# A change to a kernel

A Trainium2 kernel in Tile for eight cores. Each change is traced through the code before it is run; then its result is given, and at the end why.

## The inputs

From the reference program:

~~~python
D_MODEL = 2048
BATCH = 1
SEQ = 512
DEPTH = 1
CTX_LEN = 256
GRID_W = 64
HEAD_DIM = 128
DA_HEADS = 8
DA_HALF = HEAD_DIM // 2
MLA_HEADS = 8
MLA_NOPE = 128
MLA_ROPE = 64
MLA_V = 128
Q_RANK = 384
KV_RANK = 256
ROPE_DIM = 64
ROPE_BASE = 10000.0
D_FF = 5632
CONV_W = 3
N_MOD = 6
EPS = 1e-6
Q_BLOCK = 128
DA_WIDTH = DA_HEADS * HEAD_DIM
MLA_WIDTH = MLA_HEADS * MLA_V
MIX_WIDTH = DA_WIDTH + MLA_WIDTH
MLA_QK = MLA_NOPE + MLA_ROPE
IN_WIDTH = 3 * DA_WIDTH + Q_RANK + KV_RANK + MLA_ROPE
DA_SCALE = 1.0 / math.sqrt(DA_HALF)
MLA_SCALE = 1.0 / math.sqrt(MLA_QK)
kernel_name = "hybrid_diffattn_mla_convffn_dit_layer"
_drawn_inputs = setup_float32
def setup_float32(seed: int = 0) -> dict:
    key = jax.random.key(0)
    ks = jax.random.split(key, 24)
    f32 = jnp.float32
    def nrm(k, shape, fan_in, gain=1.0):
        return (gain * fan_in ** -0.5) * jax.random.normal(k, shape, f32)
    def gain(k, shape):
        return 1.0 + 0.05 * jax.random.normal(k, shape, f32)
    L = DEPTH
    return {
        "x": jax.random.normal(ks[0], (BATCH, SEQ, D_MODEL), f32),
        "c": jax.random.normal(ks[1], (BATCH, D_MODEL), f32),
        "ctx": jax.random.normal(ks[2], (BATCH, CTX_LEN, D_MODEL), f32),
        "c_ctx": jax.random.normal(ks[3], (D_MODEL,), f32),
        "w_ada": nrm(ks[4], (L, D_MODEL, N_MOD * D_MODEL), D_MODEL, 0.5),
        "b_ada": 0.02 * jax.random.normal(ks[5], (L, N_MOD * D_MODEL), f32),
        "norm1_w": gain(ks[6], (L, D_MODEL)),
        "w_in": nrm(ks[7], (L, D_MODEL, IN_WIDTH), D_MODEL),
        "q_norm_w": gain(ks[8], (L, Q_RANK)),
        "kv_norm_w": gain(ks[9], (L, KV_RANK)),
        "w_uq": nrm(ks[10], (L, Q_RANK, MLA_HEADS * MLA_QK), Q_RANK),
        "w_ukv": nrm(ks[11], (L, KV_RANK, MLA_HEADS * (MLA_NOPE + MLA_V)), KV_RANK),
        "lambda_q1": 0.1 * jax.random.normal(ks[12], (L, DA_HALF), f32),
        "lambda_k1": 0.1 * jax.random.normal(ks[13], (L, DA_HALF), f32),
        "lambda_q2": 0.1 * jax.random.normal(ks[14], (L, DA_HALF), f32),
        "lambda_k2": 0.1 * jax.random.normal(ks[15], (L, DA_HALF), f32),
        "subln_w": gain(ks[16], (L, HEAD_DIM)),
        "w_o": nrm(ks[17], (L, MIX_WIDTH, D_MODEL), MIX_WIDTH),
        "norm2_w": gain(ks[18], (L, D_MODEL)),
        "w_up": nrm(ks[19], (L, D_MODEL, 2 * D_FF), D_MODEL),
        "conv_w": nrm(ks[20], (L, CONV_W, D_FF), CONV_W),
        "conv_b": 0.02 * jax.random.normal(ks[21], (L, D_FF), f32),
        "w_down": nrm(ks[22], (L, D_FF, D_MODEL), D_FF),
        "final_w": gain(ks[23], (D_MODEL,)),
    }
def setup_float32(seed=0):
    import zlib
    import numpy as np
    out = dict(_drawn_inputs(seed))
    spreads = {}
    factors = {'norm1_w': 8.0,
     'q_norm_w': 8.0,
     'kv_norm_w': 8.0,
     'w_uq': 3.329,
     'lambda_q1': 7.862,
     'lambda_k1': 3.184,
     'lambda_q2': 64.0,
     'lambda_k2': 7.039,
     'subln_w': 6.104,
     'norm2_w': 3.615,
     'conv_b': 8.0}
    for name, (base, spread) in spreads.items():
        noise = np.random.default_rng([zlib.crc32(name.encode()), seed]).standard_normal(out[name].shape)
        drawn = base * np.exp(spread * noise) if base else spread * noise
        out[name] = __import__('jax').numpy.asarray(drawn.astype(out[name].dtype))
    for name, factor in factors.items():
        out[name] = (out[name] * factor).astype(out[name].dtype)
    return out
def setup_inputs():
    return {k: jnp.asarray(v).astype(jnp.bfloat16) for k, v in setup_float32(0).items()}
~~~

## The kernel

This version passes the check below. Parts that the changes do not touch are left out, as marked.

~~~python
import math
import numpy as np
import concourse.bass as bass
from concourse import mybir
from concourse.masks import make_identity
AF = mybir.ActivationFunctionType
ALU = mybir.AluOpType
AX = mybir.AxisListType
ET = mybir.EngineType
BF = mybir.dt.bfloat16
F32 = mybir.dt.float32
F16 = mybir.dt.float16
GROUPS = [list(range(8))]
W8 = ("core_a", "core_b", "hbm")
D = 2048
KC = 16
EPS = 1e-6
FF = 704
LAMBDA_INIT = 0.8 - 0.6 * math.exp(0.0)
DA_SCALE = 1.0 / 8.0
# ... lines 21 to 45 left out
def kernel(tc, ins, outs):
# ... lines 47 to 49 left out
    cst_d = nc.inline_tensor(np.ascontiguousarray(_rope_tables()).astype(np.float16), name="k_const_tables")
# ... lines 51 to 58 left out
    ):
        def psA(shape, dt=F32, name="pA"):
            return ps.tile(shape, dt, name=name, tag="A", bufs=4)
        def psS(shape, dt=F32, name="pS"):
            return ps.tile(shape, dt, name=name, tag="S", bufs=2)
# ... lines 64 to 67 left out
        def send(cc, i, dst, src, pat, mode="repeat", **kw):
            red = mode == "reduce"
            inc = cc.remote_dma_broadcast_einops(dst, src, remote_sem=cc.sems[i], **{mode: pat}, **kw)
            cc.wait_inc(cc.sems[i], inc, acquire=[dst], acquire_for_writing=[src] if red else [])
# ... lines 72 to 75 left out
        def big(dst, src, depth=3):
            i = nc.sync.dma_start(dst, src)
            if len(loads) >= depth:
                tc.add_manual_dep(
                    i.ins,
                    loads[-depth].ins.name,
                    mybir.DependencyInfo(mybir.DependencyClass.Sync, mybir.DependencyReason.DATA),
                    reason="load pacing",
                )
            loads.append(i)
            return i
# ... lines 87 to 97 left out
        wc = sb.tile([128, KC, FF], BF, name="wc", tag="T2")
        def load_c(k0, k1, eng=None):
            src = ins["w_in"][0, k0 * 128 : k1 * 128, 3072:3776].rearrange("(k p) n -> p k n", p=128)
            if eng is None:
                big(wc[:, k0:k1, :], src)
            else:
                eng.dma_start(wc[:, k0:k1, :], src)
        rowsA = sb.tile([32, 128], BF, name="rowsA")
        load_c(0, 2, nc.scalar)
        pid = nc.sync.partition_id()
        nc.scalar.dma_start(rowsA[0:16, :], ins["c"][0, :].rearrange("(k f) -> k f", f=128))
        nc.scalar.dma_start(rowsA[16:32, :], ins["c_ctx"].rearrange("(k f) -> k f", f=128))
        ident = sb.tile([128, 128], BF, name="ident")
        make_identity(nc, ident[:])
        ident16 = sb.tile([128, 128], F16, name="ident16")
        nc.vector.tensor_copy(ident16[:], ident[:])
# ... lines 114 to 121 left out
        for v in range(2):
            t = sb.tile([128, KC, 256], BF, name=f"wada1_{v}", tag="ada", bufs=4)
            for h in range(2):
                big(
                    t[:, h * 8 : h * 8 + 8, :],
                    ins["w_ada"][0, h * 1024 : h * 1024 + 1024, bass.ds(pid * 256 + v * D, 256)].rearrange(
                        "(k p) n -> p k n", p=128
                    ),
                )
                if v == 0 and h == 0:
                    nc.sync.dma_start(xo[0:64, :], ins["x"][0, bass.ds(pid * 64, 64), :])
                    nc.scalar.dma_start(xo[64:96, :], ins["ctx"][0, :, :])
# ... lines 134 to 151 stand in the diff
        adaG = sb.tile([128, 8, 8], F32, name="adaG")
# ... lines 153 to 159 stand in the diff
        junk = wk.tile([128, D], BF, name="junk", tag="part", bufs=3)
        ssx = sb.tile([128, 2], F32, name="ssx")
        CA = 1152
        nc.scalar.activation(junk[0:96, 0:CA], xo[:, 0:CA], AF.Square, accum_out=ssx[0:96, 0:1])
        nc.vector.scalar_tensor_tensor(
            junk[0:96, CA:D], xo[:, CA:D], 1.0, xo[:, CA:D], op0=ALU.mult, op1=ALU.mult, accum_out=ssx[0:96, 1:2]
        )
        nc.vector.tensor_tensor(ssx[0:96, 0:1], ssx[0:96, 0:1], ssx[0:96, 1:2], op=ALU.add)
        rx = rstd_of(ssx[0:96, 0:1], float(D), 96)
        xn = wk.tile([96, D], F16, name="xn", tag="part", bufs=3)
        xnT = []
        for h in range(2):
            nc.vector.tensor_scalar(
                xn[:, h * 1024 : h * 1024 + 1024], xo[:, h * 1024 : h * 1024 + 1024], rx[0:96], None, op0=ALU.mult
            )
        siluA = sb.tile([32, 128], F16, name="siluA")
        nc.vector.scalar_tensor_tensor(siluA[:], thA[:], 1.0, rowsA[:], op0=ALU.add, op1=ALU.mult)
        for h in range(2):
            tp = psA([128, 8, 128], F16, name="xtp")
            for k in range(8):
                kk = h * 8 + k
                nc.tensor.transpose(tp[:, k, 0:96], xn[:, kk * 128 : kk * 128 + 128], ident16[0:96, 0:96])
            t = sb.tile([128, 8, 96], F16, name=f"xnT{h}")
            if h == 0:
                nc.vector.tensor_copy(t[:], tp[:, :, 0:96])
# ... lines 185 to 191 stand in the diff
        nc.vector.tensor_scalar(cT[:].rearrange("p q k -> p (q k)"), cps[:], 0.5, None, op0=ALU.mult)
        aps = psA([128, 4, 2], name="aps")
        for v in range(2):
            for j in range(2):
                o = aps[:, v * 2 + j, :]
                for k in range(KC):
                    nc.tensor.matmul(
                        o, lhsT=wada1[v][:, k, j * 128 : j * 128 + 128], rhs=cT[:, :, k], start=(k == 0), stop=False
                    )
                nc.tensor.matmul(
                    o, lhsT=bada[0:1, v, j * 128 : j * 128 + 128], rhs=ones[0:1, 0:2], start=False, stop=True
                )
# ... lines 204 to 238 stand in the diff
        adaV = adaG[:].rearrange("p r (v j q) -> p v q r j", v=2, j=2, q=2)
        aM = sb.tile([128, 2, KC], F32, name="aM")
        for q in range(2):
            nc.vector.scalar_tensor_tensor(
# ... lines 243 to 299 stand in the diff
            t1 = wk.tile([128, 512], F32, name="rp1", tag="part", bufs=3)
            t2 = wk.tile([128, 512], F32, name="rp2", tag="part", bufs=3)
# ... lines 302 to 326 stand in the diff
            s = psS([128, 768], name="scD")
            sl = slice(i * 64, i * 64 + 64)
            for lo, hi in ((0, 512), (512, 768)):
                nc.tensor.matmul(s[:, lo:hi], lhsT=qT[sl, q0 : q0 + 128], rhs=kT[sl, lo:hi], start=True, stop=True)
            st_["D", t, i] = soft(s, "ab"[i])
        def soft(s, name):
            nm = wk.tile([128, 1], F32, name="nm" + name)
            nc.vector.tensor_reduce(nm[:], s[:], op=ALU.max, axis=AX.X, negate=True)
            P = wk.tile([128, 768], BF, name="P" + name, tag="P", bufs=4)
            sm = wk.tile([128, 1], F32, name="sm" + name)
            nc.scalar.activation(P[:], s[:], AF.Exp, bias=nm[:], scale=1.0, accum_out=sm[:])
            return P, sm
        def keys_major(P):
            tp = psA([128, 6, 128], BF, name="ptp")
            for i in range(6):
                nc.tensor.transpose(tp[:, i, :], P[:, i * 128 : i * 128 + 128], ident[:])
# ... lines 343 to 347 left out
        def combine_da(t):
            (P1, s1), (P2, s2) = st_["D", t, 0], st_["D", t, 1]
            cf = wk.tile([128, 1], F32, name="cf")
            nc.vector.reciprocal(cf[:], s2[:])
            nc.vector.scalar_tensor_tensor(cf[:], cf[:], neglam[:], s1[:], op0=ALU.mult, op1=ALU.mult)
            Wc = wk.tile([128, 768], BF, name="Wc", tag="Wn")
            nc.vector.scalar_tensor_tensor(Wc[:], P2[:], cf[:], P1[:], op0=ALU.mult, op1=ALU.add)
            e1 = wk.tile([128, 1], F32, name="e1")
            nc.vector.tensor_scalar(e1[:], s1[:], s1[:], EPS, op0=ALU.mult, op1=ALU.mult)
            st_["C", t] = Wc, e1
        def flip_da(t):
            st_["F", t] = keys_major(st_["C", t][0])
        def flop_da(t):
            st_["W", t] = keys_out(st_["F", t], "d")
        def values_da(t):
            WT, e1 = st_["W", t], st_["C", t][1]
            po = psA([128, 128], name="po")
            for i in range(6):
                nc.tensor.matmul(po[:], lhsT=WT[:, i, :], rhs=V[:, i, :], start=i == 0, stop=i == 5)
            jk = wk.tile([128, 128], BF, name="jk", bufs=1)
            so = wk.tile([128, 1], F32, name="so")
            nc.scalar.activation(jk[:], po[:], AF.Square, accum_out=so[:])
            st_["po", t] = po, rstd_of(so[:], 128.0, 128, bias=e1[:])
        def norm_da(t):
            po, ro = st_["po", t]
            ob = wk.tile([128, 128], BF, name="ob")
            nc.vector.tensor_scalar(ob[:], po[:], ro[:], None, op0=ALU.mult)
            st_["O", t] = ob
        def mix_da(t):
            pt = psA([128, 128], BF, name="ot")
            nc.tensor.transpose(pt[:], st_["O", t][:], ident[:])
            mT = wk.tile([128, 128], BF, name="mTd", bufs=4)
            nc.scalar.activation(mT[:], pt[:], AF.Copy, scale=subs[:])
            st_["md", t] = mT
        def score_mla(t):
            q0 = t * 128
            qn, qr, kn, kr, _ = st_["mla"]
            s = psS([128, 768], name="scM")
            for lo, hi in ((0, 512), (512, 768)):
                nc.tensor.matmul(s[:, lo:hi], lhsT=qn[:, q0 : q0 + 128], rhs=kn[:, lo:hi], start=True, stop=False)
                nc.tensor.matmul(s[:, lo:hi], lhsT=qr[:, q0 : q0 + 128], rhs=kr[:, lo:hi], start=False, stop=True)
            st_["M", t] = soft(s, "m")
        def prob_mla(t):
            P, s = st_["M", t]
            r = wk.tile([128, 1], F32, name="rm")
            nc.vector.reciprocal(r[:], s[:])
            Pm = wk.tile([128, 768], BF, name="Pm", tag="Wn")
            nc.vector.tensor_scalar(Pm[:], P[:], r[:], None, op0=ALU.mult)
            st_["Pm", t] = Pm
        def flip_mla(t):
            st_["Fm", t] = keys_major(st_["Pm", t])
        def flop_mla(t):
            st_["Wm", t] = keys_out(st_["Fm", t], "m")
        def values_mla(t):
            WT, Vm = st_["Wm", t], st_["mla"][4]
# ... lines 403 to 409 stand in the diff
            md, mm = st_["md", t], st_["mm", t]
            wop = wk.tile([128, D], BF, name="part", tag="part", bufs=3)
            for n in range(4):
                p = psA([128, 512], name="wops")
                sl = slice(n * 512, n * 512 + 512)
                nc.tensor.matmul(p[:], lhsT=md[:], rhs=wo[:, 0, sl], start=True, stop=False)
                nc.tensor.matmul(p[:], lhsT=mm[:], rhs=wo[:, 1, sl], start=False, stop=True)
                nc.scalar.copy(wop[:, sl], p[:])
            rs = wk.tile([128, 256], BF, name="rs")
            reduce_scatter(rs[:], wop[:], "rs")
            st_["rs", t] = rs
        def c_stats():
            ssc = sb.tile([128, 2], F32, name="ssc")
            nc.scalar.activation(junk2[0:96, 0:384], cps0[:], AF.Square, accum_out=ssc[0:96, 0:1])
            nc.scalar.activation(junk2[0:96, 384:640], cps1[:, 0:256], AF.Square, accum_out=ssc[0:96, 1:2])
            ms = wk.tile([128, 2], F32, name="msc", bufs=1)
            nc.scalar.activation(ms[0:96, 0:1], ssc[0:96, 0:1], AF.Identity, bias=epsb[0:96, 1:2], scale=192.0 / 384.0)
            nc.scalar.activation(ms[0:96, 1:2], ssc[0:96, 1:2], AF.Identity, bias=epsb[0:96, 0:1], scale=1.0 / 256.0)
            rc = wk.tile([128, 2], F32, name="rc", bufs=1)
            nc.gpsimd.tensor_tensor(rc[0:96], ms[0:96], mhalf[0:96].to_broadcast([96, 2]), op=ALU.pow)
            st_["rc"] = rc
        def c_norm():
            rc = st_["rc"]
            cN = sb.tile([96, 704], F16, name="cN", tag="T6")
            nc.vector.scalar_tensor_tensor(
                cN[:, 0:384], cps0[:], rc[0:96, 0:1], lnb[:, 0:384], op0=ALU.mult, op1=ALU.mult
            )
            nc.vector.scalar_tensor_tensor(
                cN[:, 384:640], cps1[:, 0:256], rc[0:96, 1:2], lnb[:, 384:640], op0=ALU.mult, op1=ALU.mult
            )
            nc.scalar.copy(cN[:, 640:704], cps1[:, 256:320])
            ctp = psA([128, 512], F16, name="ctp")
            for i in range(3):
                nc.tensor.transpose(
                    ctp[:, i * 64 : i * 64 + 64], cN[0:64, i * 128 : i * 128 + 128], ident16[0:64, 0:64]
                )
            for i in range(2):
                nc.tensor.transpose(
                    ctp[:, 192 + i * 96 : 288 + i * 96], cN[:, 384 + i * 128 : 512 + i * 128], ident16[0:96, 0:96]
                )
            nc.tensor.transpose(ctp[0:64, 384:480], cN[:, 640:704], ident16[0:96, 0:96])
# ... lines 451 to 461 stand in the diff
        def mla_proj():
            GC = st_["GC"]
            p = psA([128, 512], name="qrps")
            for k in range(3):
                nc.tensor.matmul(
                    p[0:64, :], lhsT=wuq[:, k, 128:192], rhs=GC[:, :, k * 64 : k * 64 + 64], start=k == 0, stop=k == 2
                )
            qrr = wk.tile([64, 512], F16, name="qrr", tag="rt", bufs=3)
            nc.scalar.copy(qrr[:], p[0:64, :])
            kr = sb.tile([64, 768], F16, name="kr")
            krr = wk.tile([64, 512], F16, name="krr", tag="rt", bufs=3)
            nc.vector.tensor_copy(krr[:].rearrange("p (r t) -> p r t", r=8), GC[0:64, :, 384:448])
            nc.gpsimd.tensor_copy(kr[:, 512:768].rearrange("p (r t) -> p r t", r=8), GC[0:64, :, 448:480])
            kn = sb.tile([128, 768], F16, name="kn")
            for lo, n, o in ((0, 64, 0), (64, 32, 512)):
                p = psA([128, 512], name="knps")
                for k in range(2):
                    b = 192 + k * 96 + lo
                    nc.tensor.matmul(
                        p[:, 0 : 8 * n], lhsT=wukv[:, k, 0:128], rhs=GC[:, :, b : b + n], start=k == 0, stop=k == 1
                    )
                nc.scalar.copy(kn[:, o : o + 8 * n], p[:, 0 : 8 * n])
            qr = sb.tile([64, 512], F16, name="qr")
            rope(kr[:, 0:512], krr[:], 64)
            rope(qr[:], qrr[:], 64)
            qn = sb.tile([128, 512], F16, name="qn")
            p = psA([128, 512], name="qnps")
            for k in range(3):
                nc.tensor.matmul(p[:], lhsT=wuq[:, k, 0:128], rhs=GC[:, :, k * 64 : k * 64 + 64], start=k == 0, stop=k == 2)
            nc.scalar.copy(qn[:], p[:])
            cks = sb.tile([128, 2, 768], F16, name="cks", tag="T6")
            for k in range(2):
                b = 192 + k * 96
                nc.gpsimd.tensor_copy(cks[:, k, 0:512].rearrange("p (r t) -> p r t", r=8), GC[:, :, b : b + 64])
                nc.gpsimd.tensor_copy(cks[:, k, 512:768].rearrange("p (r t) -> p r t", r=8), GC[:, :, b + 64 : b + 96])
# ... lines 497 to 499 left out
        def mla_values(cks):
            Vm = st_["mla"][4]
            for i0, i1 in ((0, 4), (4, 6)):
                p = psA([128, 512], name="vmps")
                for i in range(i0, i1):
                    for k in range(2):
                        nc.tensor.matmul(
                            p[:, (i - i0) * 128 : (i - i0) * 128 + 128],
                            lhsT=cks[:, k, i * 128 : i * 128 + 128],
                            rhs=wukv[:, k, 128:256],
                            start=k == 0,
                            stop=k == 1,
                        )
                nc.scalar.copy(Vm[:, i0:i1, :].rearrange("p i v -> p (i v)"), p[:, 0 : (i1 - i0) * 128])
        def ada_rest(vs, dram):
# ... lines 515 to 538 left out
            src = dram[:, :, :].rearrange("r v f -> r (v f)").unsqueeze(0).to_broadcast([16, 8, n * 128])
            nc.sync.dma_start(vb[:, vs[0] : vs[-1] + 1, :].rearrange("p v f -> p (v f)"), src)
        def ada_fold():
            nc.vector.scalar_tensor_tensor(a2b[:], vb[:, 2, :], 1.0, nb[:, 0, :], op0=ALU.add, op1=ALU.mult)
        def ada_last():
            nc.vector.tensor_scalar(vb[:, 3, :], vb[:, 3, :], 0.5, None, op0=ALU.mult)
        X2 = sb.tile([128, 4, 256], F32, name="X2")
        def row_sums(src, name):
            j2 = wk.tile([128, 256], BF, name="j2", bufs=1)
            ss = wk.tile([128, 1], F32, name="ss" + name)
            nc.scalar.activation(j2[:], src, AF.Square, accum_out=ss[:])
            p = psA([128, 1], name="stat")
            nc.tensor.matmul(p[:], lhsT=blk, rhs=ss[:], start=True, stop=True)
            return p
        def norm2_stats(t):
            x2 = X2[:, t, :]
            nc.gpsimd.tensor_tensor(x2, st_["rs", t][:], vb[:, 0, :], op=ALU.mult)
            nc.gpsimd.tensor_tensor(x2, x2, xr[:, t, :], op=ALU.add)
# ... lines 557 to 559 left out
        def norm2_share(t):
            dst = GH[t // 2][:, t % 2]
            with opened([dst], stream="gh") as cc:
                r = st_["hr", t]
                h2 = wk.tile([128, 256], F32, name="h2", tag="x3")
                nc.vector.scalar_tensor_tensor(h2[:], X2[:, t, :], r[:], a2b[:], op0=ALU.mult, op1=ALU.mult)
                h2b = wk.tile([128, 256], BF, name="h2b")
                nc.vector.tensor_tensor(h2b[:], h2[:], vb[:, 1, :], op=ALU.add)
                pt = psA([128, 2, 128], BF, name="h2t")
                for j in range(2):
                    nc.tensor.transpose(pt[:, j, :], h2b[:, j * 128 : j * 128 + 128], ident[:])
                hs = wk.tile([128, 8, 2, 16], BF, name="hs")
                for j in range(2):
# ... lines 573 to 579 stand in the diff
            w = hi - lo
            t1 = wk.tile([128, 257], F32, name="cv")
            nc.vector.tensor_scalar(
                t1[0:n, 0:w],
                gb[0:n, m, lo : lo + w],
                tap(1, m, n),
                tap(0, m, n),
                op0=ALU.mult,
                op1=ALU.add,
            )
            for j in (1, 2):
                nc.vector.scalar_tensor_tensor(
                    t1[0:n, 0:w],
                    gb[0:n, m, lo + j : lo + j + w],
                    tap(1 + j, m, n),
                    t1[0:n, 0:w],
                    op0=ALU.mult,
                    op1=ALU.add,
                )
            th = wk.tile([128, 257], F32, name="th")
            nc.scalar.activation(th[0:n, 0:w], t1[0:n, 0:w], AF.Tanh, scale=0.5)
            st_["gate", h, m] = t1, th, lo, hi, n
        def gate_mul(h, m):
            t1, th, lo, hi, n = st_["gate", h, m]
            w = hi - lo
            sg = wk.tile([128, 257], BF, name="sg")
            nc.vector.scalar_tensor_tensor(
                sg[0:n, 0:w], th[0:n, 0:w], 1.0, t1[0:n, 0:w], op0=ALU.add, op1=ALU.mult
            )
            nc.vector.tensor_tensor(aT[0:n, m, lo:hi], sg[0:n, 0:w], ub[0:n, m, lo:hi], op=ALU.mult)
            if m == 5:
                nc.vector.tensor_copy(aT[64:128, m, lo:hi], aT[0:64, m, lo:hi])
        def up(h, m):
            c0 = h * 256
            src = GH[h][:].rearrange("p t r c -> p (t r) c")
# ... lines 615 to 635 left out
        def down(t, mid=None):
            dn = wk.tile([128, D], BF, name="part2", tag="part", bufs=3)
            ts = slice(t * 128, t * 128 + 128)
            for pair in range(2):
# ... lines 640 to 655 left out
                nc.scalar.copy(dn[:, pair * 1024 : pair * 1024 + 512], P[0][:])
# ... lines 657 to 662 left out
        def last_stats(t):
            x3 = wk.tile([128, 256], F32, name="x3", tag="x3")
            nc.vector.tensor_tensor(x3[:], st_["y", t][:], vb[:, 3, :], op=ALU.mult)
            nc.vector.tensor_tensor(x3[:], x3[:], X2[:, t, :], op=ALU.add)
            st_["f", t] = x3, row_sums(x3[:], "f")
        def last_share(t):
            x3, p = st_["f", t]
            og = wk.tile([128, 8, 256], BF, name="og", tag="part", bufs=3)
            with opened([og[:]], stream="gh") as cc:
                r = rstd_of(p[:], float(D), 128)
                ob = wk.tile([128, 256], BF, name="fin")
                nc.vector.scalar_tensor_tensor(ob[:], x3[:], r[:], nb[:, 1, :], op0=ALU.mult, op1=ALU.mult)
# ... lines 675 to 678 left out
        wo = sb.tile([128, 2, D], BF, name="wo")
        wada2 = []
        def load_ada(v):
            t = sb.tile([128, KC, 256], BF, name=f"wada2_{v}", tag="ada", bufs=4)
            for a, b in ((0, 6), (6, 11), (11, 16)):
                big(
                    t[:, a:b, :],
                    ins["w_ada"][0, a * 128 : b * 128, bass.ds(pid * 256 + (v + 2) * D, 256)].rearrange(
                        "(k p) n -> p k n", p=128
# ... lines 688 to 698 stand in the diff
                xr[:, t, :],
                ins["x"][0, bass.ds(pid * 16 + t * 128, 16), :].rearrange("t (c f) -> (t c) f", f=256),
            )
        nb = sb.tile([128, 2, 256], BF, name="nb")
# ... lines 703 to 710 stand in the diff
            for i in both:
                W, off = ((wg, 0), (wu, 5632))[i]
                for a, b in zip(ks, ks[1:]):
                    big(
                        W[:, a:b, c0:c1],
                        ins["w_up"][0, a * 128 : b * 128, bass.ds(pid * FF + off + c0, c1 - c0)].rearrange(
                            "(k p) n -> p k n", p=128
# ... lines 718 to 803 stand in the diff
        nc.gpsimd.tensor_copy(wu[:, :, 704:768], wg[:, :, 640:704])
        load_ada(3)
        wd = sb.tile([128, 6, D], BF, name="wd", tag="T2")
        up(0, 0)
# ... lines 808 to 825 left out
        for m in range(5):
            big(wd[:, m, :], ins["w_down"][0, m * 128 : m * 128 + 128, :])
        for i in range(2):
            big(wd[i * 64 : i * 64 + 64, 5, :], ins["w_down"][0, 640:704, :])
# ... lines 830 to 848 left out
~~~

## The check

Each version is built for the chip and then run in the instruction-level simulator with its race detector on. The run must end, and the outputs must be finite and agree with the reference within bounds. A version can fail by a data race, a semaphore race, a deadlock, NaN or inf, wrong values, a read of memory that it has not written, or a refusal by the build. The simulator fills memory that was never written with NaN and refuses most reads of bytes that still belong to an earlier tile. Tile gives a tile its slot at its first write; tiles of one tag take their slots in the order in which the code first writes them, while other ready work may be reordered; a deadlock over slots is found when the kernel is built.

## Change 1, to the kernel above

~~~diff
--- before.py
+++ after.py
@@ -134,18 +134,15 @@
             wada1.append(t)
         bada = sb.tile([1, 6, 256], BF, name="bada")
         nc.sync.dma_start(bada[:], ins["b_ada"].rearrange("o (v n) -> o v n", v=6)[:, :, bass.ds(pid * 256, 256)])
-        rowsB = sb.tile([41, 128], BF, name="rowsB")
-        nc.vector.memset(rowsB[:], 0.0)
-        for r0, r1, w, src in (
-            (0, 16, 128, ins["norm1_w"][0, :].rearrange("(k f) -> k f", f=128)),
-            (16, 17, 128, ins["subln_w"][:, :]),
-            (17, 22, 128, ins["conv_b"][0, 0:640].rearrange("(k f) -> k f", f=128)),
-            (22, 37, 128, ins["conv_w"][0, :, 0:640].rearrange("j (k f) -> j k f", f=128)),
-            (37, 38, 64, ins["conv_b"][:, 640:704]),
-            (38, 41, 64, ins["conv_w"][0, :, 640:704]),
-        ):
-            nc.scalar.dma_start(rowsB[r0:r1, 0:w], src)
-        NQ = 2
+        rowsN = sb.tile([16, 128], BF, name="rowsN")
+        nc.sync.dma_start(rowsN[:], ins["norm1_w"][0, :].rearrange("(k f) -> k f", f=128))
+        lnb = wk.tile([96, 640], BF, name="lnb", tag="Wn")
+        for r in range(1, 8):
+            load_c(2 * r, 2 * r + 2)
+            if r == 3:
+                nc.sync.dma_start(lnb[:, 0:384], ins["q_norm_w"][0, :].partition_broadcast(96))
+                nc.sync.dma_start(lnb[:, 384:640], ins["kv_norm_w"][0, :].partition_broadcast(96))
+        NQ = 4
         KQ = KC // NQ
         G_t = sb.tile([128, NQ, 8, KQ, 96], F16, name="G", tag="T4")
         G = [G_t[:, i] for i in range(NQ)]
@@ -153,7 +150,7 @@
         first = opened([*G, adaG[:]], sems=NQ + 1)
         cc = first.__enter__()
         def send_rows(i):
-            src = xnT[i][:]
+            src = xnT[i // 2][:, (i % 2) * KQ : (i % 2) * KQ + KQ, :]
             send(cc, i, G[i].rearrange("p r k t -> p r (k t)"), src.rearrange("p k t -> p (k t)"), "R p f -> S p R f")
         thA = sb.tile([32, 128], F32, name="thA")
         nc.scalar.activation(thA[:], rowsA[:], AF.Tanh, scale=0.5)
@@ -185,7 +182,6 @@
             else:
                 nc.scalar.copy(t[:], tp[:, :, 0:96])
             xnT.append(t)
-        send_rows(0)
         cps = psA([128, 32], F16, name="cps")
         nc.tensor.transpose(cps[:], siluA[:], ident16[0:32, 0:32])
         cT = sb.tile([128, 2, KC], F16, name="cT")
@@ -204,35 +200,44 @@
         adaS = sb.tile([128, 8], F32, name="adaS")
         nc.vector.tensor_copy(adaS[:], aps[:].rearrange("p a q -> p (a q)"))
         send(cc, NQ, adaG[:], adaS[:], "R p f -> S p R f")
-        rps = psA([128, 41], BF, name="rps")
-        nc.tensor.transpose(rps[:], rowsB[:], ident[0:41, 0:41])
-        rT = sb.tile([128, 41], F32, name="rT")
-        nc.vector.tensor_copy(rT[:], rps[:])
+        rps = psA([128, 16], BF, name="rps")
+        nc.tensor.transpose(rps[:], rowsN[:], ident[0:16, 0:16])
+        n1T = sb.tile([128, 16], F32, name="n1T")
+        nc.vector.tensor_copy(n1T[:], rps[:])
         wqkv = sb.tile([128, KC, 3, 128], BF, name="wqkv", tag="T5")
-        for h in range(4):
+        def load_qkv(h):
             for s in range(3):
                 big(
                     wqkv[:, h * 4 : h * 4 + 4, s, :],
-                    ins["w_in"][
-                        0, h * 512 : (h + 1) * 512, bass.ds(pid * 128 + s * 1024, 128)
-                    ].rearrange("(k p) n -> p k n", p=128),
+                    ins["w_in"][0, h * 512 : (h + 1) * 512, bass.ds(pid * 128 + s * 1024, 128)].rearrange(
+                        "(k p) n -> p k n", p=128
+                    ),
                     depth=4,
                 )
-        cst = sb.tile([128, 1152], F16, name="cst")
-        big(cst[:], cst_d[:, :])
-        cosT, sinT, rotT = cst[:, 0:512], cst[:, 512:1024], cst[:, 1024:1152]
-        for h in range(1, 8):
-            load_c(h * 2, h * 2 + 2)
-        lnb = wk.tile([96, 640], BF, name="lnb", tag="Wn")
-        nc.sync.dma_start(lnb[:, 0:384], ins["q_norm_w"][0, :].partition_broadcast(96))
-        nc.sync.dma_start(lnb[:, 384:640], ins["kv_norm_w"][0, :].partition_broadcast(96))
-        lamv = sb.tile([128, 4, 64], BF, name="lamv")
-        for i, n in enumerate(("lambda_q1", "lambda_k1", "lambda_q2", "lambda_k2")):
-            nc.sync.dma_start(lamv[:, i, :], ins[n][0, :].partition_broadcast(128))
+        load_qkv(0)
+        load_qkv(1)
         wuq = sb.tile([128, 3, 192], BF, name="wuq")
         big(wuq[:], ins["w_uq"][0, :, :].rearrange("(k p) n -> p k n", p=128))
         wukv = sb.tile([128, 2, 256], BF, name="wukv")
         big(wukv[:], ins["w_ukv"][0, :, :].rearrange("(k p) n -> p k n", p=128))
+        load_qkv(2)
+        cst = sb.tile([128, 1152], F16, name="cst")
+        big(cst[:], cst_d[:, :])
+        cosT, sinT, rotT = cst[:, 0:512], cst[:, 512:1024], cst[:, 1024:1152]
+        load_qkv(3)
+        lamv = sb.tile([128, 4, 64], BF, name="lamv")
+        for i, n in enumerate(("lambda_q1", "lambda_k1", "lambda_q2", "lambda_k2")):
+            nc.sync.dma_start(lamv[:, i, :], ins[n][0, :].partition_broadcast(128))
+        rowsB = sb.tile([25, 128], BF, name="rowsB")
+        nc.vector.memset(rowsB[:], 0.0)
+        for r0, r1, w, src in (
+            (16, 17, 128, ins["subln_w"][:, :]),
+            (17, 22, 128, ins["conv_b"][0, 0:640].rearrange("(k f) -> k f", f=128)),
+            (22, 37, 128, ins["conv_w"][0, :, 0:640].rearrange("j (k f) -> j k f", f=128)),
+            (37, 38, 64, ins["conv_b"][:, 640:704]),
+            (38, 41, 64, ins["conv_w"][0, :, 640:704]),
+        ):
+            nc.sync.dma_start(rowsB[r0 - 16:r1 - 16, 0:w], src)
         blk_t = sb.tile([128, 128], F32, name="blk")
         big(blk_t[:], blk_d[:, :])
         blk = blk_t[:]
@@ -243,57 +248,75 @@
                 aM[:, q, :].rearrange("p (r j) -> p r j", j=2),
                 adaV[:, 1, q],
                 1.0,
-                rT[:, 0:16].rearrange("p (r j) -> p r j", j=2),
+                n1T[:].rearrange("p (r j) -> p r j", j=2),
                 op0=ALU.add,
                 op1=ALU.mult,
             )
         sM = sb.tile([128, 2, KC], F32, name="sM")
         nc.gpsimd.tensor_copy(sM[:].rearrange("p q (r j) -> p q r j", j=2), adaV[:, 0])
-        send_rows(1)
-        first.__exit__(None, None, None)
-        hT = sb.tile([128, KC, 768], F16, name="hT", tag="T3")
+        send_rows(0)
         hO = sb.tile([128, KC, 96], F16, name="hO", tag="T6")
-        for i in range(NQ):
+        cps0 = psA([96, 384], name="cps0")
+        cps1 = psA([96, 320], name="cps1")
+        for k in range(KC):
             for q, (lo, n) in enumerate(((0, 64), (64, 32))):
-                dst = hO[:, i * KQ : i * KQ + KQ, lo : lo + n]
-                av = aM[:, q, i * KQ : i * KQ + KQ].unsqueeze(2).to_broadcast([128, KQ, n])
-                sv = sM[:, q, i * KQ : i * KQ + KQ].unsqueeze(2).to_broadcast([128, KQ, n])
-                nc.gpsimd.tensor_tensor(dst, xnT[i][:, :, lo : lo + n], av, op=ALU.mult)
-                nc.gpsimd.tensor_tensor(dst, dst, sv, op=ALU.add)
-        qps = psA([128, 512], name="qps")
-        kps = psS([128, 768], name="kps")
-        vps = psS([128, 768], name="vps")
-        for k in range(KC):
-            for q, (lo, n, o) in enumerate(((0, 64, 0), (64, 32, 512))):
                 nc.vector.tensor_scalar(
-                    hT[:, k, o : o + 8 * n].rearrange("p (r t) -> p r t", r=8),
-                    G[k // KQ][:, :, k % KQ, lo : lo + n],
+                    hO[:, k, lo : lo + n],
+                    xnT[k // 8][:, k % 8, lo : lo + n],
                     aM[:, q, k : k + 1],
                     sM[:, q, k : k + 1],
                     op0=ALU.mult,
                     op1=ALU.add,
                 )
             st, sp = k == 0, k == KC - 1
-            nc.tensor.matmul(qps[:], lhsT=wqkv[:, k, 0, :], rhs=hT[:, k, 0:512], start=st, stop=sp)
-            nc.tensor.matmul(kps[:, 0:512], lhsT=wqkv[:, k, 1, :], rhs=hT[:, k, 0:512], start=st, stop=sp)
-            nc.tensor.matmul(kps[:, 512:768], lhsT=wqkv[:, k, 1, :], rhs=hT[:, k, 512:768], start=st, stop=sp)
-            for i in range(6):
-                nc.tensor.matmul(
-                    vps[:, i * 128 : i * 128 + 128],
-                    lhsT=hT[:, k, i * 128 : i * 128 + 128],
-                    rhs=wqkv[:, k, 2, :],
-                    start=st and i in (0, 4),
-                    stop=sp and i in (3, 5),
-                )
-        qraw = wk.tile([128, 512], F16, name="qraw", tag="rt", bufs=3)
-        nc.scalar.activation(qraw[:], qps[:], AF.Copy, scale=DA_SCALE)
-        kraw = wk.tile([128, 512], F16, name="kraw", tag="rt", bufs=3)
-        nc.vector.tensor_copy(kraw[:], kps[:, 0:512])
+            nc.tensor.matmul(cps0[:], lhsT=hO[:, k, :], rhs=wc[:, k, 0:384], start=st, stop=sp)
+            nc.tensor.matmul(cps1[:], lhsT=hO[:, k, :], rhs=wc[:, k, 384:704], start=st, stop=sp)
+        tick = sb.tile([128, 2], F32, name="tick")
+        nc.gpsimd.tensor_copy(tick[:, 0:1], hO[:, 3, 95:96])
+        send_rows(1)
+        nc.gpsimd.tensor_copy(tick[:, 1:2], hO[:, 15, 95:96])
+        send_rows(2)
+        send_rows(3)
+        first.__exit__(None, None, None)
+        hT = sb.tile([128, KC, 768], F16, name="hT", tag="T3")
+        qps = psA([128, 512], name="qps")
+        kps = psA([128, 512], name="kps")
+        vps = psS([128, 1024], name="vps")
+        def qkv(k0, k1):
+            for k in range(k0, k1):
+                for q, (lo, n, o) in enumerate(((0, 64, 0), (64, 32, 512))):
+                    nc.vector.tensor_scalar(
+                        hT[:, k, o : o + 8 * n].rearrange("p (r t) -> p r t", r=8),
+                        G[k // KQ][:, :, k % KQ, lo : lo + n],
+                        aM[:, q, k : k + 1],
+                        sM[:, q, k : k + 1],
+                        op0=ALU.mult,
+                        op1=ALU.add,
+                    )
+                st, sp = k == 0, k == KC - 1
+                nc.tensor.matmul(qps[:], lhsT=wqkv[:, k, 0, :], rhs=hT[:, k, 0:512], start=st, stop=sp)
+                nc.tensor.matmul(kps[:], lhsT=wqkv[:, k, 1, :], rhs=hT[:, k, 0:512], start=st, stop=sp)
+                for i in range(6):
+                    nc.tensor.matmul(
+                        vps[:, i * 128 : i * 128 + 128],
+                        lhsT=hT[:, k, i * 128 : i * 128 + 128],
+                        rhs=wqkv[:, k, 2, :],
+                        start=st and i in (0, 4),
+                        stop=sp and i == 3,
+                    )
+                nc.tensor.matmul(vps[:, 768:1024], lhsT=wqkv[:, k, 1, :], rhs=hT[:, k, 512:768], start=False, stop=sp)
         kT = sb.tile([128, 768], F16, name="kT")
-        nc.scalar.copy(kT[:, 512:768], kps[:, 512:768])
         V = sb.tile([128, 6, 128], BF, name="V")
-        nc.scalar.copy(V[:].rearrange("p i v -> p (i v)"), vps[:])
         qT = sb.tile([128, 512], F16, name="qT")
+        def qkv_out():
+            qraw = wk.tile([128, 512], F16, name="qraw", tag="rt", bufs=3)
+            nc.scalar.activation(qraw[:], qps[:], AF.Copy, scale=DA_SCALE)
+            kraw = wk.tile([128, 512], F16, name="kraw", tag="rt", bufs=3)
+            nc.vector.tensor_copy(kraw[:], kps[:])
+            nc.scalar.copy(kT[:, 512:768], vps[:, 768:1024])
+            rope(qT[:], qraw[:], 128)
+            rope(kT[:, 0:512], kraw[:], 128)
+            nc.scalar.copy(V[:].rearrange("p i v -> p (i v)"), vps[:, 0:768])
         def rope(dst, raw, rows):
             pr = psA([128, 512], name="ropeps")
             nc.tensor.matmul(pr[0:rows, :], lhsT=rotT[0:rows, 0:rows], rhs=raw, start=True, stop=True)
@@ -302,25 +325,23 @@
             nc.gpsimd.tensor_tensor(t1[0:rows, :], raw, cosT[0:rows, :], op=ALU.mult)
             nc.vector.tensor_tensor(t2[0:rows, :], pr[0:rows, :], sinT[0:rows, :], op=ALU.mult)
             nc.vector.tensor_tensor(dst, t1[0:rows, :], t2[0:rows, :], op=ALU.add)
-        cps0 = psA([96, 384], name="cps0")
-        cps1 = psA([96, 320], name="cps1")
-        def c_gemm(k0, k1):
-            for k in range(k0, k1):
-                st, sp = k == 0, k == KC - 1
-                nc.tensor.matmul(cps0[:], lhsT=hO[:, k, :], rhs=wc[:, k, 0:384], start=st, stop=sp)
-                nc.tensor.matmul(cps1[:], lhsT=hO[:, k, :], rhs=wc[:, k, 384:704], start=st, stop=sp)
+        rT = sb.tile([128, 25], F32, name="rT")
         lprod = sb.tile([128, 2, 64], F32, name="lprod")
         lsum = sb.tile([128, 2], F32, name="lsum")
-        for i in range(2):
-            nc.gpsimd.tensor_tensor(lprod[:, i, :], lamv[:, 2 * i, :], lamv[:, 2 * i + 1, :], op=ALU.mult)
-        nc.vector.tensor_reduce(lsum[:], lprod[:], op=ALU.add, axis=AX.X)
-        nc.scalar.activation(lsum[:], lsum[:], AF.Exp)
         neglam = sb.tile([128, 1], F32, name="neglam")
-        nc.vector.scalar_tensor_tensor(
-            neglam[:], lsum[:, 1:2], -LAMBDA_INIT, lsum[:, 0:1], op0=ALU.add, op1=ALU.subtract
-        )
         subs = sb.tile([128, 1], F32, name="subs")
-        nc.vector.tensor_scalar(subs[:], rT[:, 16:17], 1.0 - LAMBDA_INIT, None, op0=ALU.mult)
+        def lam_rows():
+            rps2 = psA([128, 25], BF, name="rps2")
+            nc.tensor.transpose(rps2[:], rowsB[:], ident[0:25, 0:25])
+            nc.vector.tensor_copy(rT[:], rps2[:])
+            for i in range(2):
+                nc.gpsimd.tensor_tensor(lprod[:, i, :], lamv[:, 2 * i, :], lamv[:, 2 * i + 1, :], op=ALU.mult)
+            nc.vector.tensor_reduce(lsum[:], lprod[:], op=ALU.add, axis=AX.X)
+            nc.scalar.activation(lsum[:], lsum[:], AF.Exp)
+            nc.vector.scalar_tensor_tensor(
+                neglam[:], lsum[:, 1:2], -LAMBDA_INIT, lsum[:, 0:1], op0=ALU.add, op1=ALU.subtract
+            )
+            nc.vector.tensor_scalar(subs[:], rT[:, 0:1], 1.0 - LAMBDA_INIT, None, op0=ALU.mult)
         st_ = {}
         def score_da(t, i):
             q0 = t * 128
@@ -403,7 +424,7 @@
             po = psA([128, 128], name="pom")
             for i in range(6):
                 nc.tensor.matmul(po[:], lhsT=Vm[:, i, :], rhs=WT[:, i, :], start=i == 0, stop=i == 5)
-            mT = wk.tile([128, 128], BF, name="mTm")
+            mT = wk.tile([128, 128], BF, name="mTm", bufs=4)
             nc.scalar.copy(mT[:], po[:])
             st_["mm", t] = mT
         def out_proj(t):
@@ -451,11 +472,11 @@
             st_["ctp"] = ctp
         def c_share():
             ctp = st_["ctp"]
-            cT2 = sb.tile([128, 480], F16, name="cT2", tag="xnT0")
+            cT2 = wk.tile([128, 480], F16, name="cT2", tag="rt", bufs=3)
             nc.vector.memset(cT2[64:128, 384:480], 0.0)
             nc.vector.tensor_copy(cT2[:, 0:384], ctp[:, 0:384])
             nc.vector.tensor_copy(cT2[0:64, 384:480], ctp[0:64, 384:480])
-            GC = sb.tile([128, 8, 480], F16, name="GC", tag="T5")
+            GC = sb.tile([128, 8, 480], F16, name="GC", tag="ada", bufs=4)
             with opened([GC[:]], stream="c") as cc:
                 send(cc, 0, GC[:], cT2[:], "R p f -> S p R f")
             st_["GC"] = GC
@@ -573,7 +594,7 @@
                     nc.vector.tensor_copy(hs[:, :, j, :], pt[:, j, :].rearrange("p (t c) -> p c t", c=8))
                 send(cc, 0, dst, hs[:].rearrange("p c j t -> p (c j t)"), "R p f -> S p R f")
         def tap(j, m, n):
-            c = 17 + j * 5 + m if m < 5 else 37 + j
+            c = 1 + j * 5 + m if m < 5 else 21 + j
             return rT[0:n, c : c + 1]
         def conv_gate(h, m, n):
             lo, hi = (0, 255) if h == 0 else (255, 512)
@@ -688,11 +709,6 @@
                     ),
                 )
             wada2.append(t)
-        load_ada(0)
-        for i in range(2):
-            big(wo[:, i, :], ins["w_o"][0, bass.ds(pid * 128 + i * 1024, 128), :])
-        load_ada(1)
-        load_ada(2)
         xr = sb.tile([128, 4, 256], BF, name="xr")
         for t in range(4):
             nc.sync.dma_start(
@@ -703,8 +719,6 @@
         for i, src in enumerate((ins["norm2_w"][0, :], ins["final_w"])):
             v = src.rearrange("(c f) -> c f", f=256)
             nc.sync.dma_start(nb[:, i, :], v.unsqueeze(0).to_broadcast([16, 8, 256]))
-        wg = sb.tile([128, KC, FF], BF, name="wg", tag="T4")
-        wu = sb.tile([128, KC, 768], BF, name="wu", tag="T3")
         vb = sb.tile([128, 4, 256], BF, name="vb")
         a2b = sb.tile([128, 256], F32, name="a2b")
         def load_up(c0, c1, ks, both=(0, 1)):
@@ -718,86 +732,93 @@
                         ),
                     )
         junk2 = wk.tile([128, 640], BF, name="junk2", tag="P", bufs=4)
+        c_stats()
+        c_norm()
+        c_share()
+        load_ada(0)
+        for i in range(2):
+            big(wo[:, i, :], ins["w_o"][0, bass.ds(pid * 128 + i * 1024, 128), :])
+        load_ada(1)
+        load_ada(2)
+        qkv(0, 8)
+        cks = mla_proj()
+        qkv(8, 12)
+        lam_rows()
+        mla_values(cks)
+        score_mla(0)
+        qkv(12, 16)
+        wg = sb.tile([128, KC, FF], BF, name="wg", tag="T4")
+        wu = sb.tile([128, KC, 768], BF, name="wu", tag="T3")
         load_up(0, 256, (0, 6, 11, 16))
         load_up(256, FF, (0, 3, 6, 9, 12, 16), (0,))
-        c_gemm(0, 5)
-        rope(qT[:], qraw[:], 128)
-        rope(kT[:, 0:512], kraw[:], 128)
-        c_gemm(5, 13)
+        qkv_out()
+        prob_mla(0)
+        flip_mla(0)
+        score_mla(1)
+        flop_mla(0)
         score_da(0, 0)
+        values_mla(0)
+        prob_mla(1)
+        flip_mla(1)
         score_da(0, 1)
-        c_gemm(13, KC)
-        c_stats()
+        flop_mla(1)
+        score_mla(2)
+        values_mla(1)
+        combine_da(0)
+        flip_da(0)
         score_da(1, 0)
-        combine_da(0)
-        c_norm()
+        prob_mla(2)
+        flip_mla(2)
+        flop_da(0)
+        values_da(0)
         score_da(1, 1)
-        flip_da(0)
-        c_share()
-        flop_da(0)
+        flop_mla(2)
+        norm_da(0)
+        values_mla(2)
+        mix_da(0)
         combine_da(1)
-        values_da(0)
-        score_da(2, 0)
         flip_da(1)
-        norm_da(0)
-        score_da(2, 1)
+        score_mla(3)
+        out_proj(0)
         flop_da(1)
         values_da(1)
-        mix_da(0)
-        combine_da(2)
-        cks = mla_proj()
+        score_da(2, 0)
+        prob_mla(3)
         norm_da(1)
-        flip_da(2)
-        score_mla(0)
-        flop_da(2)
+        flip_mla(3)
+        score_da(2, 1)
         mix_da(1)
-        values_da(2)
-        mla_values(cks)
-        score_mla(1)
-        prob_mla(0)
-        norm_da(2)
-        flip_mla(0)
-        score_da(3, 0)
-        flop_mla(0)
-        prob_mla(1)
-        values_mla(0)
-        flip_mla(1)
-        mix_da(2)
-        out_proj(0)
-        score_da(3, 1)
-        flop_mla(1)
-        values_mla(1)
+        flop_mla(3)
         out_proj(1)
+        values_mla(3)
         GH = [sb.tile([128, 2, 8, 256], BF, name=f"GH{h}", tag="ada", bufs=4) for h in range(2)]
         gu = sb.tile([128, 6, 1026], BF, name="gu", tag="T5")
         gb, ub = gu[:, :, 0:514], gu[:, :, 514:1026]
         aT = sb.tile([128, 6, 512], BF, name="aT", tag="ada", bufs=4)
+        combine_da(2)
+        flip_da(2)
+        score_da(3, 0)
         ada_rest((0, 1, 2), vec_d)
         load_up(256, FF, (0, 3, 6, 9, 12, 16), (1,))
+        flop_da(2)
+        values_da(2)
+        score_da(3, 1)
+        norm_da(2)
         combine_da(3)
+        mix_da(2)
         flip_da(3)
-        score_mla(2)
-        flop_da(3)
-        values_da(3)
-        prob_mla(2)
-        norm_da(3)
-        flip_mla(2)
-        mix_da(3)
         ada_fold()
         norm2_stats(0)
-        score_mla(3)
-        flop_mla(2)
+        flop_da(3)
+        out_proj(2)
         norm2_rstd(0)
-        values_mla(2)
+        values_da(3)
         norm2_stats(1)
         norm2_share(0)
-        prob_mla(3)
+        norm_da(3)
         norm2_rstd(1)
-        flip_mla(3)
-        out_proj(2)
+        mix_da(3)
         norm2_share(1)
-        flop_mla(3)
-        values_mla(3)
         out_proj(3)
         nc.vector.memset(gb[:, :, 0:1], 0.0)
         nc.vector.memset(gb[:, :, 513:514], 0.0)
~~~

### Trace

1. Hunks in order.
 - 134: `rowsB` [41,128] gives way to `rowsN` [16,128]; `lnb` (tag Wn) and seven `load_c` calls move up; NQ becomes 4.
 - 153: `send_rows` takes a quarter of the rows.
 - 185: the early `send_rows(0)` goes.
 - 204: `rps`/`n1T` shrink; the loads are reordered; `rowsB` becomes [25,128].
 - 243: `hO` is built on VectorE with `cps0`/`cps1`; `tick` is new; `qkv` becomes a function; context K moves to `vps[:, 768:1024]`.
 - 302: `lam_rows`.
 - 403: `mTm` gets 4 buffers.
 - 451: `cT2` moves to tag rt and `GC` to tag ada.
 - 573: new `tap` columns.
 - 688 to 718: call order; `wg`/`wu` are made later.

2. Row constants. Does any column land wrong? `rowsB[r0 - 16:r1 - 16, 0:w]` gives subln row 0, conv_b 1–5, conv_w 6–20, and the short pieces at 21 and 22–24. `tap`: j=0, m=0 gives 1; j=3, m=4 gives 1+15+4=20; m=5 gives 21+j, that is 21 to 24. `subs` reads `rT[:, 0:1]`. Rows 21–24 past column 64 hold zeros from the memset. `n1T` has 16 columns, row k being chunk k, and r*2+j = k in `aM`. All agree. `lam_rows()` writes `rT`, `neglam` and `subs` before `combine_da(0)` and `mix_da(0)`.

3. Row exchange. `G_t` is [128,4,8,4,96] F16 = 24576 bytes, and the old 2x8x8x96 is the same. i=0 sends `xnT[0][:, 0:4]`, i=1 `xnT[0][:, 4:8]`, i=3 `xnT[1][:, 4:8]`. The reader takes `G[k // KQ][:, :, k % KQ, ...]`: k=0 gives G[0],0; k=7 gives G[1],3; k=15 gives G[3],3. The quarter is contiguous in (k t). Semaphores: `sems=NQ + 1` is 5, and the adaG send uses index 4, so none is shared. All sends lie before `first.__exit__`. The body of `opened` is left out.

4. Can a send wait on something that waits on it? By data, `send_rows(0)` needs only `xnT`. The ticks need `hO`, which needs `aM` and `sM`, hence adaG, whose send was issued earlier. None needs G. No cycle.

5. `hO` operands: `tensor_scalar` on VectorE with F16 input and two F32 [128,1] scalars; the Trainium skill asks that two pointer scalars share a dtype, and they do. Columns 0:64 and 64:96 cover all 96 of each k. `wc`: k 0–1 come through the scalar queue and `load_c(2 * r, 2 * r + 2)`, r=1..7, covers 2–15. Each is written before its matmul.

6. The new PSUM layout. `vps` [128,1024] F32 is 4096 bytes, two banks; two S slots plus four A banks make 8. In the second bank lie i=4, i=5 and columns 768:1024. At k=0, i=4 carries start=True and clears that bank's bits; i=5 and the context-K matmul, start=False, find clear bits and overwrite. That is the one-first_mm idiom the Trainium skill allows for disjoint columns. At k=7 all accumulate; at k=15 i=3 stops the first bank and context K stops the second.
 Could context K be placed ahead of i=4, since its weights (s=1) load before s=2? Then i=4's start would clear its bits and k=1 would overwrite. Two TensorE instructions on one bank of a tile keep queue order, so the program's order holds. Closed.

7. A slots (4), by first write: cps0, cps1, ctp, qps, kps, qrps, knps, knps, two ropeps, qnps, rps2, two vmps. `qkv` writes only when called, so ctp precedes qps. cps0 and cps1 end in `c_norm`, ctp in `c_share`. While qps and kps stay open until `qkv_out`, two slots serve the rest, each tile emptied by a copy or by `rope`'s multiply with no need of a later A tile. `rps2` ends at its `tensor_copy`. No cycle.
 Later: Fm2 and F0 together, then po0; in the tail stat, po and h2t are at most three. F2 is open across `ada_rest`, whose PSUM lines are left out; F2 ends with `flop_da(2)`.

8. S slots: vps holds one from `qkv(0, 8)` to `qkv_out`; `score_mla(0)` takes the other, and its `soft` frees it. `score_mla(1)` follows `qkv_out`. This fits.

9. Tag ada, four slots of 8192 bytes; GC is 8x480x2 = 7680. First writes: wada1_0, wada1_1, GC, wada2_0, then wada2_1 and wada2_2 in slots whose `aps` matmuls are done. GH0 takes a slot freed after `mla_proj` or `ada_rest`. GC's remote write sits in `opened([GC[:]])`, and its slot is fresh. T5 is now wqkv then gu (12312 bytes), gu first written by the memset after all `qkv`.

10. Tag rt, three slots of 1024 bytes: cT2 (960), qrr, krr, then qraw and kraw. qraw may take cT2's slot: has the send finished reading it? The send takes `cT2[:]` as its source and the tile is released only after its accessors, just as `hs`, a rotating `wk` tile, is sent. Rows 64:128 of 384:480 are set by the memset. Closed.

11. T3/T4/T6. `wg` and `wu` are first written by `load_up`, after `qkv(12, 16)`, so G and hT have all their readers in the program before them. No load that `qkv` needs stands behind these: wqkv, cst and load_ada come earlier. T6: hO (read by matmuls and ticks), cN, cks, in order.

12. Rotating attention tiles. Tag P (4): junk2, M0, M1, D00, D01, M2; at most three live, with `combine_da(0)` before `score_da(1, 0)`. smm: each `prob_mla(t)` precedes `score_mla(t+1)`. Wn: each tile is flipped before the next is written. mm0, mm1 and mm2 live before `out_proj(0)`, within 4 buffers. rs: `out_proj(2)` follows `norm2_stats(0)`, so two are live.

13. Name order. `rope` is defined after `qkv_out` but before any call; `rT`, `cps0`, `wg` and `wu` are bound before the functions using them are called. `st_["mla"]` is set in left-out lines of `mla_proj`, called before `mla_values` and `score_mla(0)`. V, kT and qT are written in `qkv_out`, ahead of `score_da(0, 0)`. Space: `mTm` adds at most 768 bytes, rowsN, n1T and tick a few hundred; the total cannot be formed.

14. Weighing: no fault was followed to an end. The riskiest new access is context K accumulating at `vps[:, 768:1024]` with start=False; `start=st and i in (0, 4)`, issued before it on the same bank, closes it. Residual risk lies in the left-out `opened` and `ada_rest` lines and the five semaphores. The forecast is that the version passes.

Verdict before the run: it passes the check (chance of passing: 80 in 100).

### Result

The version passed the check.

## Why change 1 passed

A near version deadlocked:

~~~text
concourse.bass_interp.DeadlockException: Deadlock detected!
Tile wg_411 (needed by I-459, InstDMACopy from kernel.py::77) is waiting for a slot of tag 'T4' of pool 'sb' (bufs=1); all of that tag's slots are held by G_149.
If the tiles on a line above must be live at the same time, raise bufs= for their tag or give some of them another tag.
Core 0, ins I-460, InstDMACopy from kernel.py::77 deadlocked waiting for instruction I-459, InstDMACopy from kernel.py::77 to start in instruction I-460
Core 0, ins I-461, InstDMACopy from kernel.py::77 deadlocked waiting for instruction I-460, InstDMACopy from kernel.py::77 to start in instruction I-461
[cut]
~~~

From that version to this one:

~~~diff
--- before.py
+++ after.py
@@ -720,6 +720,4 @@
             v = src.rearrange("(c f) -> c f", f=256)
             nc.sync.dma_start(nb[:, i, :], v.unsqueeze(0).to_broadcast([16, 8, 256]))
-        wg = sb.tile([128, KC, FF], BF, name="wg", tag="T4")
-        wu = sb.tile([128, KC, 768], BF, name="wu", tag="T3")
         vb = sb.tile([128, 4, 256], BF, name="vb")
         a2b = sb.tile([128, 256], F32, name="a2b")
@@ -743,6 +741,4 @@
         load_ada(1)
         load_ada(2)
-        load_up(0, 256, (0, 6, 11, 16))
-        load_up(256, FF, (0, 3, 6, 9, 12, 16), (0,))
         qkv(0, 8)
         cks = mla_proj()
@@ -752,4 +748,8 @@
         score_mla(0)
         qkv(12, 16)
+        wg = sb.tile([128, KC, FF], BF, name="wg", tag="T4")
+        wu = sb.tile([128, KC, 768], BF, name="wu", tag="T3")
+        load_up(0, 256, (0, 6, 11, 16))
+        load_up(256, FF, (0, 3, 6, 9, 12, 16), (0,))
         qkv_out()
         prob_mla(0)
~~~

The change could most easily have broken in tags T3 and T4. `wg` must take the slot of `G` (T4) and `wu` the slot of `hT` (T3). In this version `load_up(0, 256, (0, 6, 11, 16))` follows `qkv(12, 16)`, so every read of `G` and every access of `hT` is written before the first write of either weight tile.

The near version called both `load_up` lines before `qkv(0, 8)`. Its message shows I-459 waiting for `wg_411`'s T4 slot, held by `G_149`, with I-460 and I-461 behind it. The rest is cut, so the closing edge is likely, not shown. Only `qkv` remained to read `G`, and it first writes `hT`. With the loads earlier, `wu` was first written ahead of `hT`, so `hT` had to follow `wu` in T3. The `wu` loads were issued on `nc.sync` behind the blocked `wg` loads, and `wg` waited for `G`.

The deciding rule, from the check's statement, is that tiles of one tag take slots at their first writes, in code order. Moving the `tile()` calls alone should change nothing (not run). The kernel before the change was protected because its inline `for k in range(KC)` loop used `G` and `hT` before the loads. The near version's deadlock was found at build, so no program from it reaches a chip.

The trace in hindsight. The forecast was right. Step 11 decided it: it placed `wg` and `wu` after `qkv(12, 16)`, so all users of `G` and `hT` come first. It did not spell out that an earlier load would also put `wu` ahead of `hT`, and step 14 ranked the PSUM accumulation as riskiest instead. 

The pass settles for the simulator the doubts about slots, PSUM order and the five semaphores. Steps 3, 7 and 13 rested partly on left-out lines, as they say. Step 10 closed the reuse of `cT2`'s slot by the release after all accessors and by analogy with `hs`; the lines of `opened` are left out, so the printed code alone does not show it.

To carry over. When loads into a reused single-slot tag move earlier, check that every access of the previous tile is written before the first load. Check also that no later tile of another such tag, needed by those accesses, now has its first write behind the moved loads.
